# Rework of the adaLN column production into staged PE fill work, with paired-head attention scores and a new bank and event schedule in the gate loop

A Trainium2 kernel in Tile, reviewed for correctness before it was run.

## The reference

~~~python
import math
import jax, jax.numpy as jnp
from jax import lax
import numpy as np
D_MODEL = 1024
BATCH = 1
SEQ = 256
DEPTH = 1
ATT_HEADS = 8
HEAD_DIM = 64
ATT_WIDTH = ATT_HEADS * HEAD_DIM
MOBA_BLOCK = 256
MOBA_TOPK = 3
Q_CHUNK = 64
ATT_SCALE = 1.0 / math.sqrt(HEAD_DIM)
SSM_WIDTH = D_MODEL // 2
SSM_GROUP = 16
SSM_GROUPS = SSM_WIDTH // SSM_GROUP
SSM_STATE = 64
DT_MIN = 1e-3
DT_MAX = 1e-1
D_FF = 2816
N_ADA = 9
EPS = 1e-6
NEG = -1e30
IN_SPLITS = [ATT_WIDTH, 2 * ATT_WIDTH, 3 * ATT_WIDTH, 3 * ATT_WIDTH + SSM_WIDTH,
             3 * ATT_WIDTH + SSM_WIDTH + D_MODEL]
IN_COLS = 3 * ATT_WIDTH + SSM_WIDTH + 2 * D_MODEL
kernel_name = "hybrid_moba_s5_macaron_adaln"
def rmsnorm(x, g):
    xf = x.astype(jnp.float32)
    y = xf * lax.rsqrt(jnp.mean(xf * xf, axis=-1, keepdims=True) + EPS)
    return (y * g.astype(jnp.float32)).astype(x.dtype)
def modulate(h, shift, scale):
    return h * (1.0 + scale[:, None, :]) + shift[:, None, :]
def swiglu(h, w_gu, w_down):
    g, u = jnp.split(h @ w_gu, 2, axis=-1)
    return (jax.nn.silu(g) * u) @ w_down
def alibi_slopes():
    return jnp.asarray([2.0 ** (-8.0 * (h + 1) / ATT_HEADS) for h in range(ATT_HEADS)],
                       dtype=jnp.float32)
def moba_attention(q, k, v):
    bsz, s = q.shape[0], q.shape[1]
    nb = -(-s // MOBA_BLOCK)
    s_pad = nb * MOBA_BLOCK
    n_sel = min(MOBA_TOPK, nb)
    pad = ((0, 0), (0, s_pad - s), (0, 0), (0, 0))
    q, k, v = [jnp.pad(t, pad).transpose(0, 2, 1, 3) for t in (q, k, v)]
    kb = k.reshape(bsz, ATT_HEADS, nb, MOBA_BLOCK, HEAD_DIM)
    vb = v.reshape(bsz, ATT_HEADS, nb, MOBA_BLOCK, HEAD_DIM)
    kmean = jnp.mean(kb.astype(jnp.float32), axis=3)
    slopes = alibi_slopes()[None, :, None, None]
    bi = jnp.arange(bsz)[:, None, None]
    hi = jnp.arange(ATT_HEADS)[None, :, None]
    blk_ids = jnp.arange(nb)
    key_off = jnp.arange(MOBA_BLOCK)
    def chunk(ci):
        q0 = ci * Q_CHUNK
        own = q0 // MOBA_BLOCK
        qc = lax.dynamic_slice_in_dim(q, q0, Q_CHUNK, axis=2)
        tq = (q0 + jnp.arange(Q_CHUNK)).astype(jnp.float32)
        gate = jnp.einsum('bhqd,bhnd->bhqn', qc.astype(jnp.float32), kmean)
        gate = jnp.where(blk_ids < own, gate, NEG)
        _, sel = lax.top_k(gate, n_sel)
        scores, vals = [], []
        for j in range(n_sel):
            idx = sel[..., j]
            kj = kb[bi, hi, idx]
            vj = vb[bi, hi, idx]
            sj = jnp.einsum('bhqd,bhqkd->bhqk', qc, kj).astype(jnp.float32) * ATT_SCALE
            kpos = (idx[..., None] * MOBA_BLOCK + key_off).astype(jnp.float32)
            sj = sj - slopes * (tq[:, None] - kpos)
            sj = jnp.where(j < own, sj, NEG)
            scores.append(sj)
            vals.append(vj)
        ko = lax.dynamic_slice_in_dim(k, own * MOBA_BLOCK, MOBA_BLOCK, axis=2)
        vo = lax.dynamic_slice_in_dim(v, own * MOBA_BLOCK, MOBA_BLOCK, axis=2)
        so = jnp.einsum('bhqd,bhkd->bhqk', qc, ko).astype(jnp.float32) * ATT_SCALE
        dist = tq[:, None] - (own * MOBA_BLOCK + key_off).astype(jnp.float32)[None, :]
        so = jnp.where(dist >= 0, so - slopes * dist, NEG)
        scores.append(so)
        p = jax.nn.softmax(jnp.concatenate(scores, axis=-1), axis=-1).astype(v.dtype)
        p = p.reshape(bsz, ATT_HEADS, Q_CHUNK, n_sel + 1, MOBA_BLOCK)
        out = jnp.einsum('bhqk,bhkd->bhqd', p[..., n_sel, :], vo)
        for j in range(n_sel):
            out = out + jnp.einsum('bhqk,bhqkd->bhqd', p[..., j, :], vals[j])
        return out
    out = lax.map(chunk, jnp.arange(s_pad // Q_CHUNK))
    out = out.transpose(1, 0, 3, 2, 4).reshape(bsz, s_pad, ATT_WIDTH)
    return out[:, :s]
def s5_mixer(u, lam_re, lam_im, log_dt, b_re, b_im, c_re, c_im, d_skip, w_glu, b_glu):
    bsz, s, _ = u.shape
    f32 = jnp.float32
    uf = u.astype(f32)
    ug = uf.reshape(bsz, s, SSM_GROUPS, SSM_GROUP)
    lr, li = lam_re.astype(f32), lam_im.astype(f32)
    dt = jnp.exp(log_dt.astype(f32))[:, None]
    mag = jnp.exp(lr * dt)
    ang = li * dt
    ab_re, ab_im = mag * jnp.cos(ang), mag * jnp.sin(ang)
    nr, ni = ab_re - 1.0, ab_im
    den = lr * lr + li * li
    f_re = (nr * lr + ni * li) / den
    f_im = (ni * lr - nr * li) / den
    br, bim = b_re.astype(f32), b_im.astype(f32)
    bb_re = f_re[..., None] * br - f_im[..., None] * bim
    bb_im = f_re[..., None] * bim + f_im[..., None] * br
    bu_re = jnp.einsum('bsgc,gpc->sbgp', ug, bb_re)
    bu_im = jnp.einsum('bsgc,gpc->sbgp', ug, bb_im)
    a_re = jnp.broadcast_to(ab_re, bu_re.shape)
    a_im = jnp.broadcast_to(ab_im, bu_im.shape)
    def combine(e1, e2):
        a1r, a1i, b1r, b1i = e1
        a2r, a2i, b2r, b2i = e2
        return (a2r * a1r - a2i * a1i,
                a2r * a1i + a2i * a1r,
                a2r * b1r - a2i * b1i + b2r,
                a2r * b1i + a2i * b1r + b2i)
    _, _, xr, xi = lax.associative_scan(combine, (a_re, a_im, bu_re, bu_im), axis=0)
    y = (jnp.einsum('sbgp,gcp->bsgc', xr, c_re.astype(f32))
         - jnp.einsum('sbgp,gcp->bsgc', xi, c_im.astype(f32)))
    y = y.reshape(bsz, s, SSM_WIDTH) + d_skip.astype(f32) * uf
    y = jax.nn.gelu(y)
    y = y * jax.nn.sigmoid(y @ w_glu.astype(f32) + b_glu.astype(f32))
    return y.astype(u.dtype)
def setup_inputs(seed: int = 0) -> dict:
    key = jax.random.key(seed)
    ks = jax.random.split(key, 32)
    n = lambda k, shape, s: jax.random.normal(k, shape, jnp.float32) * s
    L, D, G, P, C = DEPTH, D_MODEL, SSM_GROUPS, SSM_STATE, SSM_GROUP
    lam_im0 = jnp.pi * jnp.arange(P, dtype=jnp.float32)
    return {
        "x": n(ks[0], (BATCH, SEQ, D), 1.0),
        "c": n(ks[1], (BATCH, D), 1.0),
        "w_ada": n(ks[2], (L, D, N_ADA * D), D ** -0.5),
        "b_ada": n(ks[3], (L, N_ADA * D), 0.01),
        "norm_ffn1": 1.0 + n(ks[4], (L, D), 0.02),
        "w_ffn1_in": n(ks[5], (L, D, 2 * D_FF), D ** -0.5),
        "w_ffn1_out": n(ks[6], (L, D_FF, D), D_FF ** -0.5),
        "norm_mix": 1.0 + n(ks[7], (L, D), 0.02),
        "w_in": n(ks[8], (L, D, IN_COLS), D ** -0.5),
        "lam_re": -0.5 + n(ks[9], (L, G, P), 0.01),
        "lam_im": lam_im0 + n(ks[10], (L, G, P), 0.01),
        "log_dt": jax.random.uniform(ks[11], (L, G), jnp.float32,
                                     math.log(DT_MIN), math.log(DT_MAX)),
        "ssm_b_re": n(ks[12], (L, G, P, C), (2 * C) ** -0.5),
        "ssm_b_im": n(ks[13], (L, G, P, C), (2 * C) ** -0.5),
        "ssm_c_re": n(ks[14], (L, G, C, P), (2 * P) ** -0.5 * 4.0),
        "ssm_c_im": n(ks[15], (L, G, C, P), (2 * P) ** -0.5 * 4.0),
        "ssm_d": n(ks[16], (L, SSM_WIDTH), 1.0),
        "w_glu": n(ks[17], (L, SSM_WIDTH, SSM_WIDTH), SSM_WIDTH ** -0.5),
        "b_glu": n(ks[18], (L, SSM_WIDTH), 0.01),
        "w_br_att": n(ks[19], (L, ATT_WIDTH, D), ATT_WIDTH ** -0.5),
        "w_br_ssm": n(ks[20], (L, SSM_WIDTH, D), SSM_WIDTH ** -0.5),
        "w_out": n(ks[21], (L, D, D), D ** -0.5),
        "norm_ffn2": 1.0 + n(ks[22], (L, D), 0.02),
        "w_ffn2_in": n(ks[23], (L, D, 2 * D_FF), D ** -0.5),
        "w_ffn2_out": n(ks[24], (L, D_FF, D), D_FF ** -0.5),
        "norm_final": 1.0 + n(ks[25], (D,), 0.02),
    }
def reference(x, c, w_ada, b_ada, norm_ffn1, w_ffn1_in, w_ffn1_out, norm_mix, w_in,
              lam_re, lam_im, log_dt, ssm_b_re, ssm_b_im, ssm_c_re, ssm_c_im, ssm_d,
              w_glu, b_glu, w_br_att, w_br_ssm, w_out, norm_ffn2, w_ffn2_in, w_ffn2_out,
              norm_final):
    bsz, s, _ = x.shape
    for l in range(DEPTH):
        ada = jax.nn.silu(c) @ w_ada[l] + b_ada[l]
        sh1, sc1, g1, sh2, sc2, g2, sh3, sc3, g3 = jnp.split(ada, N_ADA, axis=-1)
        h = modulate(rmsnorm(x, norm_ffn1[l]), sh1, sc1)
        x = x + 0.5 * g1[:, None, :] * swiglu(h, w_ffn1_in[l], w_ffn1_out[l])
        h = modulate(rmsnorm(x, norm_mix[l]), sh2, sc2)
        q, k, v, u, ga, gs = jnp.split(h @ w_in[l], IN_SPLITS, axis=-1)
        hd = (bsz, s, ATT_HEADS, HEAD_DIM)
        y_att = moba_attention(q.reshape(hd), k.reshape(hd), v.reshape(hd))
        y_ssm = s5_mixer(u, lam_re[l], lam_im[l], log_dt[l], ssm_b_re[l], ssm_b_im[l],
                         ssm_c_re[l], ssm_c_im[l], ssm_d[l], w_glu[l], b_glu[l])
        merged = (jax.nn.sigmoid(ga) * (y_att @ w_br_att[l])
                  + jax.nn.sigmoid(gs) * (y_ssm @ w_br_ssm[l]))
        x = x + g2[:, None, :] * (merged @ w_out[l])
        h = modulate(rmsnorm(x, norm_ffn2[l]), sh3, sc3)
        x = x + 0.5 * g3[:, None, :] * swiglu(h, w_ffn2_in[l], w_ffn2_out[l])
    return rmsnorm(x, norm_final)
_first_inputs = setup_inputs
def setup_inputs(seed=0):
    import zlib
    import numpy as np
    out = dict(_first_inputs(seed))
    spreads = {}
    factors = {}
    for name, (base, spread) in spreads.items():
        noise = np.random.default_rng([zlib.crc32(name.encode()), seed]).standard_normal(out[name].shape)
        drawn = base * np.exp(spread * noise) if base else spread * noise
        out[name] = __import__('jax').numpy.asarray(drawn.astype(out[name].dtype))
    for name, factor in factors.items():
        out[name] = (out[name] * factor).astype(out[name].dtype)
    return out
_narrow_inputs = setup_inputs
def setup_inputs(seed=0):
    out = dict(_narrow_inputs(seed))
    wider = {'b_ada': 5.4,
     'norm_ffn1': 7.7,
     'norm_mix': 9.7,
     'lam_re': 12.0,
     'b_glu': 12.0,
     'norm_ffn2': 8.77,
     'norm_final': 3.15}
    for name, times in wider.items():
        mean = out[name].mean()
        out[name] = (mean + times * (out[name] - mean)).astype(out[name].dtype)
    return out
_drawn_inputs = setup_inputs
def setup_inputs(seed=0):
    import zlib
    import numpy as np
    out = dict(_drawn_inputs(seed))
    spreads = {}
    factors = {}
    for name, (base, spread) in spreads.items():
        noise = np.random.default_rng([zlib.crc32(name.encode()), seed]).standard_normal(out[name].shape)
        drawn = base * np.exp(spread * noise) if base else spread * noise
        out[name] = __import__('jax').numpy.asarray(drawn.astype(out[name].dtype))
    for name, factor in factors.items():
        out[name] = (out[name] * factor).astype(out[name].dtype)
    return out
~~~

## The kernel before

This version passed the check below.

Parts that the change does not touch are left out, as marked.

~~~python
import math
from collections import deque
from contextlib import ExitStack
import concourse.bass as bass
import concourse.tile as tile
from concourse import mybir
from concourse._compat import with_exitstack
from concourse.masks import make_identity
F32 = mybir.dt.float32
F32R = mybir.dt.float32r
I32 = mybir.dt.int32
AF = mybir.ActivationFunctionType
ALU = mybir.AluOpType
S = 256
D = 1024
FF = 2816
KD = D // 128
NPAIR = FF // 256
HEADS = 8
SCALE = 0.125
EPS = 1e-6
MAGIC = 12582912.0
NC4 = S // 4
NRAW = 4
LATE = 6
NSPLIT = 5
AHEAD = 4
FILL_DELAY = 4
PUMP = 1
MIX_ADA = (0, 0, 1, 1, 1, 1, 1, 1, 1, 1, 1, 1, 1, 1)
HOLD = 3
RAWS = 2
KTILES = 7
WARM = (10, 0, 2, 2, 4)
HOOKS = ((3, 6, 7, 9), (6, 9, 10, 11))
ORDERED = 2
E_ = mybir.EngineType
MAN = None
STREAMED = ("h_hi", "h_lo", "big0", "big1", "ssm_L", "ssm_Pr", "ssm_Pi")
FILL = (
# ... lines 41 to 46 left out
PADW = 32
WN = 128
@with_exitstack
def kernel_body(ctx, tc, T, out):
    nc = tc.nc
    parts = {}
    def part(name):
        parts[name] = ctx.enter_context(tc.tile_pool(name=name, bufs=1))
# ... lines 55 to 62 left out
    part("str0").tile([128, PAD0 // 4], F32, name="pad0")
# ... lines 64 to 68 left out
    part("wts").tile([128, PADW // 4], F32, name="padw")
    place.update(w_hi="wts", w_lo="wts")
    pool = part("pool")
    class Const:
        def tile(self, shape, dt, name):
            return parts[place.get(name, "const")].tile(shape, dt, name=name)
    const = Const()
    psum = ctx.enter_context(tc.tile_pool(name="psum", bufs=1, space=bass.MemoryType.PSUM))
    def bank(i):
        return psum.tile([128, 512], F32, tag=f"bank{i}", name=f"bank{i}")
    def sb(tag, shape, dt=F32, bufs=1, name=None):
        return parts[place.get(tag, "pool")].tile(shape, dt, tag=tag, name=name or tag, bufs=bufs)
    x, w_ada, w_in = T["x"], T["w_ada"][0], T["w_in"][0]
    NFF = FF // 128
# ... lines 83 to 133 left out
    def ffn_units(w_gu, w_down, first, spread):
# ... lines 135 to 142 left out
        for kind, a in ffn_plan(first) + [("out", o) for o in range(NFF - HOLD, NFF)]:
# ... lines 144 to 149 left out
            elif a % 2 == 0:
                units.append(lambda a=a: row_unit(w_down, a))
        total, put, room = len(spread), 0, len(units) - 5
        for n, u in enumerate(units):
            u()
# ... lines 155 to 163 left out
    def quarter_units(w, n):
        for j in range(n):
            add_unit(
                [4, 512], [(slice(None), w[:, j * 512:(j + 1) * 512].rearrange("(k p) c -> p k c", p=128))],
                [lambda r: r[:, :, 0:256], lambda r: r[:, :, 256:512]],
            )
    def v_units():
        for j in range(2):
            add_unit(
                [4, 512], [(slice(None), w_in[j * 512:(j + 1) * 512, 1024:1536].rearrange("(k p) c -> p k c", p=128))],
                [lambda r: r[:, 0:2, :], lambda r: r[:, 2:4, :]],
            )
    for n, c0 in enumerate((0, 256, 512, 768, 1536, 1792)):
# ... lines 177 to 189 left out
    ffn_units(T["w_ffn2_in"][0], T["w_ffn2_out"][0], 0, [(8, j) for j in range(4)])
    state = {"loaded": 0, "split": 0, "q": 0, "bank": 3}
    done = set()
    raw_tiles = {}
    split_tiles = {}
    acc = {}
    pe_fill = deque()
    def load():
        while state["loaded"] < len(raw_items) and (state["loaded"] < NRAW or state["loaded"] - NRAW in done):
            i = state["loaded"]
            a, b = raw_items[i][1]
            r = sb("raw", [128, 2048], bufs=NRAW)[:, 0:a * b].rearrange("p (a b) -> p a b", a=a)
            for cs, src in raw_items[i][2]:
                nc.sync.dma_start(out=r[:, :, cs], in_=src)
            raw_tiles[i] = r
            state["loaded"] += 1
    def consume_ada(i):
        v, j = raw_items[i][3:]
# ... lines 208 to 211 left out
        for k in range(2):
            cs = csil[:, 2 * j + k, 0:1]
            if j == 0 and k == 0:
                nc.vector.tensor_scalar(a, r[:, k, :], cs, None, op0=ALU.mult)
            else:
                nc.vector.scalar_tensor_tensor(out=a, in0=r[:, k, :], scalar=cs, in1=a, op0=ALU.mult, op1=ALU.add)
        if j == 3:
# ... lines 219 to 222 left out
    def run_ada(i):
        while i < len(raw_items) and raw_items[i][0] == "a" and i not in done:
            consume_ada(i)
            finish(i)
            i += 1
    def split_hi(k):
        i, view = quanta[k]
        r = view(raw_tiles[i])
        a, b = r.shape[1:]
        hi = sb("w_hi", [128, 1024], F32R, bufs=NSPLIT)[:, 0:a * b].rearrange("p (a b) -> p a b", a=a)
        nc.scalar.copy(hi, r)
        state["split"] += 1
        return k, r, hi
    def split_lo(k, r, hi):
        i = quanta[k][0]
        a, b = r.shape[1:]
        lo = sb("w_lo", [128, 1024], F32R, bufs=NSPLIT)[:, 0:a * b].rearrange("p (a b) -> p a b", a=a)
        nc.vector.tensor_tensor(out=lo, in0=r, in1=hi.bitcast(F32), op=ALU.subtract)
        split_tiles[k] = (hi, lo)
        if k + 1 == len(quanta) or quanta[k + 1][0] != i:
            raw_tiles.pop(i)
            finish(i)
            run_ada(i + 1)
    def ensure_split(q):
        while state["split"] <= min(q, len(quanta) - 1) and quanta[state["split"]][0] in raw_tiles:
            split_lo(*split_hi(state["split"]))
    def fill(force=False):
        if pe_fill and (force or pe_fill[0][0] <= state["q"]):
            pe_fill.popleft()[1]()
    def nextq(ahead=AHEAD):
        q = state["q"]
        state["q"] += 1
        ensure_split(q + ahead)
        assert q in split_tiles
# ... lines 257 to 261 left out
    rows = [const.tile([n, 128], F32, name=f"rows{i}") for i, n in enumerate((8, 80, 56))]
    nc.sync.dma_start(out=rows[0], in_=T["c"].rearrange("o (k p) -> (o k) p", p=128))
    xn = [sb(f"ssm_G{t}", [128, D]) for t in range(2)]
    for t in range(2):
        nc.sync.dma_start(out=xn[t], in_=x[0, t * 128:(t + 1) * 128, :])
    load()
    nc.gpsimd.dma_start(out=rows[1][0:72, :], in_=T["b_ada"].rearrange("o (k p) -> (o k) p", p=128))
    nc.gpsimd.dma_start(out=rows[1][72:80, :], in_=T["norm_ffn1"].rearrange("o (k p) -> (o k) p", p=128))
    def small_loads():
        r0 = 0
        for nm in ("lam_re", "lam_im"):
            nc.gpsimd.dma_start(out=rows[2][r0:r0 + 16, :], in_=T[nm][0].rearrange("(i g) p -> i (g p)", g=2))
            r0 += 16
        for nm, n in (("norm_mix", 8), ("norm_ffn2", 8), ("ssm_d", 4), ("b_glu", 4)):
            nc.gpsimd.dma_start(out=rows[2][r0:r0 + n, :], in_=T[nm].rearrange("o (k p) -> (o k) p", p=128))
            r0 += n
        nc.gpsimd.dma_start(out=ldt2, in_=T["log_dt"].rearrange("o (i g) -> (o g) i", g=2))
    ones = const.tile([128, 128], F32, name="ones")
    nc.vector.memset(ones, 1.0)
    one1 = ones[:, 0:1]
    mhalf = const.tile([128, 2], F32, name="mhalf")
    nc.vector.memset(mhalf, -0.5)
    ident = const.tile([128, 128], F32, name="ident")
    make_identity(nc, ident)
    csil = const.tile([128, KD, 32], F32, name="csil")
    nc.gpsimd.memset(csil, 0.0)
    xT = const.tile([128, KD, S], F32, name="xT")
    ldt2 = const.tile([2, 16], F32, name="ldt2")
    sel = const.tile([2, 2, 64], F32, name="sel")
    cols0 = const.tile([128, 80], F32, name="cols0")
    cols = const.tile([128, 56], F32, name="cols")
    bada = cols0[:, 0:72].rearrange("p (v k) -> p v k", k=KD)
    ldt = const.tile([128, 16], F32, name="ldt")
    norm_cols = {1: cols0[:, 72:80], 4: cols[:, 32:40], 7: cols[:, 40:48]}
    hbglu = const.tile([128, 4], F32, name="hbglu")
    dq = const.tile([128, 16], F32, name="dq")
    lam_r, lam_i = cols[:, 0:16], cols[:, 16:32]
    def small_inputs():
        p = bank(7)
        nc.tensor.transpose(p[:, 0:56], rows[2], ident[0:56, 0:56])
        nc.tensor.matmul(p[:, 64:80], sel.rearrange("k a b -> k (a b)"), ldt2, start=True, stop=True)
        nc.vector.tensor_copy(cols, p[:, 0:56])
        nc.vector.tensor_copy(ldt, p[:, 64:80])
        nc.vector.tensor_scalar(hbglu, cols[:, 52:56], 0.5, None, op0=ALU.mult)
        dv = dq.rearrange("p (j n) -> p j n", n=4)
        for n in range(4):
            nc.scalar.copy(dv[96:128, :, n], cols[32 * n:32 * n + 32, 48:52])
    ada = {v: const.tile([128, KD], F32, name=f"ada{v}") for v in range(9)}
    def ada_cols(v, p, ks):
        o, b = ada[v][:, ks], bada[:, v, ks]
        if v in norm_cols:
            nc.vector.scalar_tensor_tensor(out=o, in0=p, scalar=1.0, in1=b, op0=ALU.add, op1=ALU.add)
            nc.vector.tensor_tensor(out=o, in0=o, in1=norm_cols[v][:, ks], op=ALU.mult)
        else:
            nc.vector.tensor_tensor(out=o, in0=p, in1=b, op=ALU.add)
            if v % 3 == 2:
                nc.vector.tensor_scalar(o, o, 0.5, None, op0=ALU.mult)
    def ada_done(v):
        a = acc.pop(v)
        def do_cols():
            p = bank(state["bank"])
            for q in range(4):
                nc.tensor.matmul(
                    p[32 * q:32 * q + 32, 0:256], ones[:, 0:32], a[:, q * 256:(q + 1) * 256], start=True, stop=True,
                    tile_position=(0, 32 * q),
                )
            rs = sb("ada_rows", [128, 256])
            nc.scalar.copy(rs, p[:, 0:256])
            for n in range(2):
                nc.tensor.matmul(
                    p[:, 256 + n:264:2], rs[:, n * 128:(n + 1) * 128], ident[:, ::32], start=True, stop=True
                )
            ada_cols(v, p[:, 256:264], slice(0, KD))
        pe_fill.append((state["q"] + FILL_DELAY, do_cols))
    block_sb = {}
    def ada_block_mm(b):
        i = 2 * b
        r = raw_tiles.pop(i)
        p = bank(7)
        for k in range(KD):
            q = 32 * (k % 4)
            nc.tensor.matmul(
                p[q:q + 32, 0:256], csil[:, k, :], r[:, k, :], start=(k < 4), stop=(k >= 4), tile_position=(0, q)
            )
        finish(i)
        a = sb("acc", [128, 256], bufs=2)
        nc.scalar.copy(a, p[:, 0:256])
        block_sb[b] = a
    def ada_block_cols(b):
        a = block_sb.pop(b)
        p = bank(7)
        for n in range(2):
            nc.tensor.matmul(p[:, n:n + 1], a[:, n * 128:(n + 1) * 128], one1, start=True, stop=True)
        ks = slice(b, b + 1)
        ada_cols(1, p[:, 0:1], ks)
        ada_cols(0, p[:, 1:2], ks)
    def rstd_of(sums):
        r = sb("rstd", [128, 4], bufs=2)
        nc.vector.tensor_scalar(r[:, 0:2], sums, 1.0 / D, EPS, op0=ALU.mult, op1=ALU.add)
        nc.gpsimd.tensor_tensor(out=r[:, 2:4], in0=r[:, 0:2], in1=mhalf, op=ALU.pow)
        return r[:, 2:4]
    def rstd_rows(r, p):
        dg = sb("diag", [128, S])
        nc.vector.tensor_tensor(
            out=dg.rearrange("p (t c) -> p t c", t=2), in0=ident.unsqueeze(1).to_broadcast([128, 2, 128]),
            in1=r.unsqueeze(2).to_broadcast([128, 2, 128]), op=ALU.mult,
        )
        nc.tensor.matmul(p[:, 0:S], ones, dg, start=True, stop=True)
        return p[:, 0:S]
    def new_h():
        return sb("h_hi", [128, KD, S], F32R), sb("h_lo", [128, KD, S], F32R)
    def make_h(h, l, rb, ks):
        A, B = ada[3 * l + 1], ada[3 * l]
        pend = []
        def low():
# ... lines 377 to 380 left out
            )
        for k in ks:
            t = sb("h_t", [128, S], bufs=3)
            nc.vector.scalar_tensor_tensor(
                out=t, in0=xT[:, k, :], scalar=A[:, k:k + 1], in1=rb, op0=ALU.mult, op1=ALU.mult
            )
            nc.scalar.activation(h[0][:, k, :], t, AF.Identity, bias=B[:, k:k + 1])
            pend.append((k, t))
            if len(pend) > 1:
                low()
        while pend:
# ... lines 392 to 420 left out
    def square(g, sq):
        nc.scalar.activation(sq, xT[:, 2 * g:2 * g + 2, :], AF.Square)
    def token_sums(p, parts, first=True, last=True):
        for n, z in enumerate(parts):
            for t in range(2):
                nc.tensor.matmul(
                    p[:, t:t + 1], z[:, t * 128:(t + 1) * 128], one1, start=(first and n == 0 and t == 0),
                    stop=(last and n == len(parts) - 1 and t == 1),
                )
        return p[:, 0:2]
    def proj_tail(ob, ws, acts, gate, each):
# ... lines 432 to 439 left out
        add_to(sq[:, 0], sq[:, 3])
        return lambda: [sq[:, 0, n, :] for n in range(2)]
    def final_tail(ob, ws, acts, gate, each):
        total, sq = sb("silu", [128, 2, S]), sb("act_f", [128, 2, S])
        for g in range(2):
            tail_group(g, ob, ws, acts, gate)()
            square(g, sq if g else total)
            each(g)
        add_to(total, sq)
        with tc.manual_schedule():
            p = bank(2)
            for g in range(2, 4):
                add = tail_group(g, ob, ws, acts, gate)
                if g == 3:
                    token_sums(p, [total[:, n, :] for n in range(2)], True, False)
                add()
                sq = sb(f"a{g}", [128, 2, S])
# ... lines 457 to 460 left out
                if g == 2:
                    last = sq
            r = rstd_of(token_sums(p, [sq[:, n, :] for n in range(2)], False, True))
            each(2)
            each(3)
        return r
    XW = S + 2
    def raw_rows(l, first_tag):
        A, B = ada[3 * l + 1], ada[3 * l]
# ... lines 470 to 483 left out
        return xg, each
    def raw_pair(xg, bs, ahead=AHEAD, mid=None, late=None):
        w = [nextq(ahead)]
        if mid:
            mid()
        w.append(nextq(ahead))
        for k in range(KD):
            if late and k == LATE:
# ... lines 492 to 504 left out
    def evac_tile(g):
        return sb(("silu", "act_f")[g % 2], [128, 2, S])
    def ffn(h, gate, first, step, each, prepare=None, raw=None, final=False):
        acts = {}
        ng = 0 if first else 4
# ... lines 510 to 583 left out
    def small(name, shape=P16):
        return const.tile(list(shape), F32, name=name)
# ... lines 586 to 588 left out
    def stt(o, a, s, b, op0, op1):
        nc.vector.scalar_tensor_tensor(out=o, in0=a, scalar=s, in1=b, op0=op0, op1=op1)
    def ts1(o, a, s0, op0, s1=None, op1=None):
        if op1 is None:
            nc.vector.tensor_scalar(o, a, s0, None, op0=op0)
        else:
            nc.vector.tensor_scalar(o, a, s0, s1, op0=op0, op1=op1)
    def scratch(n):
        return [const.tile(P16, F32, name=f"scr{next(scr_n)}") for _ in range(n)]
    def exp_exact(o, a):
# ... lines 599 to 615 left out
        yield
        nc.vector.tensor_scalar(t.bitcast(I32), t.bitcast(I32), 23, None, op0=ALU.logical_shift_left)
        yield
        stt(o, p, 1.0, t, ALU.add, ALU.mult)
        yield
    PI_A = 3.140625
    PI_B = 0.0009670257568359375
    PI_C = 6.277114152908325e-07
# ... lines 624 to 655 left out
    def together(*gens):
        gens = list(gens)
        while gens:
            for g in list(gens):
                if next(g, gens) is gens:
                    gens.remove(g)
                else:
                    yield
    def cmul(o_r, o_i, a_r, a_i, b_r, b_i, tmp):
# ... lines 665 to 673 left out
    def csq(o_r, o_i, a_r, a_i):
# ... lines 675 to 678 left out
        tt(o_r, o_r, t, ALU.subtract)
    b_buf = sb("kT", [128, 3, 16, 16])
    b_raw, ptmp = [b_buf[:, 0], b_buf[:, 1]], b_buf[:, 2]
    pc_buf = sb("qT", [128, 4, 16, 16])
    pcs = [[pc_buf[:, 2 * i], pc_buf[:, 2 * i + 1]] for i in range(2)]
    c_raw = [sb(n, [128, 4, 2, 64]) for n in ("ssm_Pr", "ssm_Pi")]
# ... lines 685 to 693 left out
    def ssm_prep():
# ... lines 695 to 726 left out
        R = sb("ssm_R", [128, 16, NC4])
        yield
        yield
        nc.scalar.copy(R, bc(mag, NC4))
        nc.gpsimd.memset(R[:, :, 0:1], 0.0)
        ssm["R"] = R
        yield
        pw = pcs
        def place(dst, tau, srcs):
            for d, s in zip(dst, srcs):
                for g in range(2):
                    nc.scalar.copy(d[64 * g:64 * g + 64, :, tau, g, :], s[64 * g:64 * g + 64])
        cur = pw[0]
        yield from cmul(cur[0], cur[1], b_raw[0], b_raw[1], bc(f_r, 16), bc(f_i, 16), ptmp)
        for n in range(1, 4):
            nxt = pw[n % 2]
            yield from cmul(nxt[0], nxt[1], cur[0], cur[1], bc(a_r, 16), bc(a_i, 16), ptmp)
            place(Gp, 4 - n, cur)
            cur = nxt
            yield
        yield
        place(Gp, 0, cur)
        prep_ok[0] = False
        yield
        yield
        Cc = pcs[1]
        for i in range(2):
            p = bank(3)
            for j in range(4):
                nc.tensor.transpose(
                    p[:, j * 128:(j + 1) * 128], c_raw[i][:, j].rearrange("p a b -> p (a b)"), ident
                )
            pv = p.rearrange("p (i g c) -> p i g c", g=2, c=16)
            for g in range(2):
                rs = slice(64 * g, 64 * g + 64)
                for d in (Cc[i][rs], Cm[i][rs, :, g, :]):
                    nc.scalar.activation(d, pv[rs, :, g, :], AF.Copy, scale=-1.0 if i else 1.0)
            yield
        G = [sb(f"ssm_G{i}", [128, 16, 128]) for i in range(2)]
        for i in range(2):
            for q in range(4):
                p = bank(2 + q % 2)
                for n in range(4):
                    nc.tensor.transpose(
                        p[:, n * 128:(n + 1) * 128],
                        Gp[i][:, 4 * q + n].rearrange("p t g c -> p (t g c)"), ident,
                    )
                nc.scalar.copy(
                    G[i][:, 4 * q:4 * q + 4, :].rearrange("p a b -> p (a b)"), p
                )
# ... lines 777 to 793 left out
        for j in range(4):
            nc.tensor.transpose(p[:, j * 128:(j + 1) * 128], kt[:, j * 128:(j + 1) * 128], ident)
        yield
        L = ssm_L
        pq = p.rearrange("p (i c) -> p i c", c=32)
        k0 = sb("ssm_U", [128, 16, 32])
        hi = slice(96, 128)
        tt(k0[hi], ident[hi, 96:128].unsqueeze(1).to_broadcast([32, 16, 32]),
           dq[hi].unsqueeze(2).to_broadcast([32, 16, 32]), ALU.mult)
        tt(k0[hi], k0[hi], pq[hi], ALU.add)
        for t0 in range(4):
            rs = slice(32 * t0, 32 * t0 + 32)
            for t1 in range(t0, 4):
                s = 3 - (t1 - t0)
                src = k0[hi] if s == 3 else pq[32 * s:32 * s + 32]
                nc.scalar.copy(L[rs, :, t1, :], src)
        ssm["L"] = L
        yield
        H = [sb(f"big{i}", [128, 16, 4, 2, 16]) for i in range(2)]
# ... lines 813 to 834 left out
        E = [(si, co)]
# ... lines 836 to 857 left out
    dist = const.tile([128, S], F32, name="dist")
# ... lines 859 to 866 left out
    def prepare(kb, i):
        at = HOOKS[kb == 1]
        if i == at[0]:
            ada_block_mm(kb)
        if i == at[1]:
            ada_block_cols(kb)
            make_h(h, 0, rb0, (kb,))
        if i == at[2]:
            ensure_split(2 * kb)
        if i == at[3]:
            ensure_split(2 * kb + 1)
        if i > 2 and kb > 1:
            pump(1, True)
    start = ExitStack()
    start.enter_context(tc.manual_schedule())
    warm_p = bank(6)
    def warm(n):
        for _ in range(n):
            nc.tensor.matmul(warm_p[:, 0:WN], ones, ones[:, 0:1].to_broadcast([128, WN]), start=True, stop=True)
    warm(WARM[0])
    nc.scalar.activation(const.tile([128, 1], F32, name="act0"), one1, AF.Silu)
    colp = bank(7)
    nc.tensor.transpose(colp[:, 0:8], rows[0], ident[0:8, 0:8])
    nc.scalar.activation(csil[:, :, 0:1], colp[:, 0:8].unsqueeze(2), AF.Silu)
    ss = const.tile([128, 2], F32, name="ss0")
# ... lines 892 to 894 left out
    for t in range(2):
        nc.scalar.activation(sb("ssm_L", [128, D]), xn[t], AF.Square, accum_out=ss[:, t:t + 1])
        for k in range(KD):
            c0 = (k % 2) * S + t * 128
            nc.tensor.transpose(xb[k // 2][:, c0:c0 + 128], xn[t][:, k * 128:(k + 1) * 128], ident)
        warm(WARM[1 + t])
    x_copy(0, nc.vector.tensor_copy)
# ... lines 902 to 904 left out
    colp = bank(7)
    nc.tensor.transpose(colp[:, 0:80], rows[1], ident[0:80, 0:80])
    nc.vector.tensor_copy(cols0, colp[:, 0:80])
    ada_block_mm(0)
# ... lines 909 to 933 left out
    def pump(n, early=False):
        for _ in range(n):
            if prep_ok[0] or not early:
                next(prep, None)
    xg = []
    def raw_start(l, first_tag):
# ... lines 940 to 945 left out
    def norm_pair(total, b, bs):
# ... lines 947 to 949 left out
        def mid():
            nc.vector.tensor_tensor(
                out=dg.rearrange("p (t c) -> p t c", t=2), in0=ident.unsqueeze(1).to_broadcast([128, 2, 128]),
                in1=r.unsqueeze(2).to_broadcast([128, 2, 128]), op=ALU.mult,
            )
        def late():
            nc.tensor.matmul(p[:, 256:512], ones, dg, start=True, stop=True)
            nc.scalar.copy(rb, p[:, 256:512])
        raw_pair(xg, bs, 2, mid, late)
        turn.close()
        return rb
    total = ffn(h, ada[2], KTILES, step1, lambda: raw_start(1, 2), prepare=prepare)
    qT = sb("qT", [128, 4, S])
    qb = sb("rawb", [128, 8])
    pairs = [[bank(0), bank(1)], [bank(4), bank(5)], [bank(6), bank(7)]]
    raw_pair(xg, pairs[0], 2)
    rb = norm_pair(total, 2, pairs[1])
    for _ in prep:
        pass
    kT = sb("kT", [128, 4, S])
    attn_consts()
    def raw_evac(n):
        for c in range(2):
            j = 2 * n + c
            t = sb("act_f", [128, 2, S])[:, c, :]
            scaled(t, pairs[n][c], rb, qb, j)
            nc.scalar.activation((qT, kT)[j // 4][:, j % 4, :], t, AF.Identity, bias=qb[:, j:j + 1])
    raw_evac(0)
    raw_pair(xg, pairs[2])
    raw_evac(1)
    pairs.append([bank(0), bank(1)])
    raw_pair(xg, pairs[3])
    raw_evac(2)
    raw_evac(3)
    h = new_h()
    make_h(h, 1, rb, range(KD))
    vb = [bank(2), bank(3)]
    vt = [sb(f"v{t}", [128, 512]) for t in range(2)]
    for q in range(4):
        w = nextq()
        for kk in range(2):
            k = 2 * q + kk
            for t in range(2):
                ts = slice(t * 128, (t + 1) * 128)
                mm3(vb[t], (h[0][:, k, ts], h[1][:, k, ts]), (w[0][:, kk, :], w[1][:, kk, :]), k == 0, k == KD - 1)
    for t in range(2):
        nc.scalar.copy(vt[t], vb[t])
    U = sb("ssm_U", [128, 16, NC4 + 1])
    nc.gpsimd.memset(U[:, :, 0:1], 0.0)
    for j in range(4):
        p = bank(4 + j)[:, 0:S]
        tile_b(p, nextq(), h, KD)
        fill()
        pv = p.rearrange("p (c t) -> p t c", t=4)
        for n in range(4):
            for t in range(4):
                o = U[32 * t:32 * t + 32, 4 * j + n, 1:NC4 + 1]
                i_ = pv[32 * n:32 * n + 32, t, :]
                if t < 2:
                    nc.scalar.copy(o, i_)
                else:
                    nc.vector.tensor_copy(o, i_)
    S_b = {}
    def s_mm(f):
        S_b[f] = (bank(2), bank(3))
        for i in range(8):
            for n in range(2):
                nc.tensor.matmul(
                    S_b[f][n][:, i * 64:(i + 1) * 64], ssm["G"][n][:, 8 * f + i, :],
                    U[:, 8 * f + i, 0:NC4], start=True, stop=True,
                )
    Xs = {}
    scan_b = []
    def scan(f):
# ... lines 1024 to 1029 left out
        if f == 0:
            scan_b.append(sb("a3", [128, 2] + shp[1:]))
        b = scan_b[0][:, f]
        flat = lambda z: z.rearrange("p a b -> p (a b)")
        tt(a, Pr, sr, ALU.mult)
        tt(b, Pi, si, ALU.mult)
# ... lines 1036 to 1055 left out
    def y_mm(f, m):
# ... lines 1057 to 1060 left out
        for y in range(3):
            for n in range(4):
                i = 4 * jj + n
                ii = 8 * f + i
                if y < 2:
                    st, mv = ssm["H"][y][:, ii, t].rearrange("p g c -> p (g c)"), Xs[f][y][:, i, :]
                else:
                    st, mv = ssm["L"][:, ii, t, :], U[:, ii, 1:NC4 + 1]
                nc.tensor.matmul(
                    o[32 * n:32 * n + 32], st, mv, start=(y == 0), stop=(y == 2), tile_position=(0, 32 * n)
                )
    yg = {}
    def gelu(f):
        if f == 0:
            yt = sb("a2", [128, 4, S])
            yg.update({j: yt[:, j, :] for j in range(4)})
        for j in range(2):
            nc.scalar.activation(
                yg[2 * f + j].rearrange("p (c t) -> p t c", t=4),
                Y_b[f][:, j * S:(j + 1) * S].rearrange("p (t c) -> p t c", t=4), AF.Gelu_apprx_tanh,
            )
    at_s = []
    sc_b = {}
    pn = {}
    ya = []
    pv_b = {}
    def qk_mm(hd):
        j, o = hd // 2, 64 * (hd % 2)
        p = bank(0)
        sc_b[hd] = p
        nc.tensor.matmul(p[:, 0:128], qT[o:o + 64, j, 0:128], kT[o:o + 64, j, 0:128], start=True, stop=True)
        nc.tensor.matmul(p[:, 128:384], qT[o:o + 64, j, 128:256], kT[o:o + 64, j, :], start=True, stop=True)
    def softmax(hd):
        p = sc_b.pop(hd)
        bt = sb("at_bias", [128, S])
        nc.scalar.mul(bt, dist, -(2.0 ** -(hd + 1)) / SCALE)
        if not at_s:
            at_s.append(sb("a4", [128, 2, 512]))
        s = at_s[0][:, hd % 2, 0:384]
        st = sb("at_st", [128, 8], bufs=2)
        e = sb("at_e", [128, 384], bufs=2)
        regs = [(slice(0, 128), slice(128, 256)), (slice(128, 384), slice(0, 256))]
        for n, (r, b) in enumerate(regs):
            nc.vector.tensor_tensor_reduce(
                out=s[:, r], in0=bt[:, b], in1=p[:, r], scale=1.0, scalar=-3.0e38,
                op0=ALU.add, op1=ALU.max, accum_out=st[:, n:n + 1],
            )
        nc.vector.tensor_scalar(st[:, 2:4], st[:, 0:2], -SCALE, None, op0=ALU.mult)
        for n, (r, b) in enumerate(regs):
            nc.scalar.activation(
                e[:, r], s[:, r], AF.Exp, bias=st[:, 2 + n:3 + n], scale=SCALE, accum_out=st[:, 4 + n:5 + n]
            )
        nc.vector.reciprocal(st[:, 6:8], st[:, 4:6])
        for n, (r, b) in enumerate(regs):
            nc.vector.tensor_scalar(e[:, r], e[:, r], st[:, 6 + n:7 + n], None, op0=ALU.mult)
        pn[hd] = e
    pts = {}
    def p_t(hd):
        e = pn.pop(hd)
        p = bank(1)
        for n in range(3):
            nc.tensor.transpose(p[:, n * 128:(n + 1) * 128], e[:, n * 128:(n + 1) * 128], ident)
        t = sb(("silu", "act_f")[hd % 2], [128, 384])
        nc.scalar.copy(t[:, 0:256], p[:, 0:256])
        nc.scalar.copy(t[:, 256:384], p[:, 256:384])
        pts[hd] = t
    def pv_mm(hd):
        if hd % 2 == 0:
            return
        j = hd // 2
        p = bank(7)
        pv_b[j] = p
        if not ya:
            ya.extend(sb(n, [128, 4, S], F32R) for n in ("ssm_Pr", "ssm_Pi"))
        for n in range(2):
            for i in (hd - 1, hd):
                o = 64 * (i % 2)
                cs = slice(i * 64, i * 64 + 64)
                if n == 0:
                    nc.tensor.matmul(p[o:o + 64, 0:256], vt[0][:, cs], pts[i][:, 0:256], start=True, stop=False)
                else:
                    nc.tensor.matmul(p[o:o + 64, 128:256], vt[1][:, cs], pts.pop(i)[:, 256:384], start=False, stop=True)
        if hd % 2 == 1:
            pp = pv_b.pop(j)[:, 0:S]
            nc.scalar.copy(ya[0][:, j, :], pp)
            nc.vector.tensor_tensor(out=ya[1][:, j, :], in0=pp, in1=ya[0][:, j, :].bitcast(F32), op=ALU.subtract)
    s_mm(0)
    sg = [scan(0), scan(1)]
    gt = [sb(f"ssm_G{i}", [128, KD, S]) for i in range(2)]
    events = {}
    state["bank"] = 1
    def at(n, f, *a):
        events.setdefault(n, []).append((f, a))
    for hd in range(8):
        n = 2 * hd - (hd > 6)
        at(n, qk_mm, hd)
        at(n, softmax, hd)
        at(n + 1, p_t, hd)
        at(n + 2, pv_mm, hd)
    for n in range(3):
        at(n, lambda: next(sg[0], None))
        at(n + 2, lambda: next(sg[1], None))
    at(1, s_mm, 1)
    narrow = deque((f, m) for f in range(2) for m in range(8))
    at(12, gelu, 0)
    at(13, gelu, 1)
    for n in range(16):
        g, j = divmod(n, 8)
        p = bank(4 + n % 3)[:, 0:S]
        hi, lo = nextq()
        for k in range(KD):
            mm3(p, (hi[:, k, :], lo[:, k, :]), hk(h, k), k == 0, k == KD - 1)
            if n > 5 and k % 3 == 1 and narrow:
                y_mm(*narrow.popleft())
        nc.scalar.activation(gt[g][:, j, :], p, AF.Tanh, scale=0.5)
        for f, a in events.get(n, []):
            f(*a)
        fill()
    yy = (sb("h_hi", [128, KD, S], F32R), sb("h_lo", [128, KD, S], F32R))
    yh = [y[:, 0:4, :] for y in yy]
    ys = [y[:, 4:8, :] for y in yy]
    for j in range(4):
        nc.scalar.copy(yh[0][:, j, :], yg[j])
        nc.vector.tensor_tensor(out=yh[1][:, j, :], in0=yg[j], in1=yh[0][:, j, :].bitcast(F32), op=ALU.subtract)
    def glu():
        for q in range(2):
            p = bank(2 + q)
            w = nextq()
            tgs = sb(f"a{q}", [128, 2, S])
            for c in range(2):
                tile_b(p[:, c * S:(c + 1) * S], w, yh, 4, c * 128)
            for c in range(2):
                j = 2 * q + c
# ... lines 1194 to 1210 left out
    for q in range(4):
# ... lines 1212 to 1216 left out
        p3 = p.rearrange("p (a b) -> p a b", a=2)
        js = slice(2 * q, 2 * q + 2)
        mt = sb(f"a{3 + q % 2}", [128, 2, S])
        stt(mt, gt[1][:, js, :], 1.0, p3, ALU.add, ALU.mult)
        tt(m1[:, js, :], m1[:, js, :], mt, ALU.add)
        nc.scalar.copy(mg[0][:, js, :], m1[:, js, :])
        tt(mg[1][:, js, :], m1[:, js, :], mg[0][:, js, :].bitcast(F32), ALU.subtract)
    state["bank"] = 3
    ob = out_banks()
    for k in range(KD - HOLD):
        w = nextq()
        for j in range(KD):
            proj_mm(ob, w, (mg[0][:, k, :], mg[1][:, k, :]), j, k == 0, False)
        fill()
    while pe_fill:
        fill(True)
    ws = [nextq(ahead=NSPLIT - 1 - i) for i in range(HOLD)]
    ks = range(KD - HOLD, KD)
    each = raw_start(2, 0)
    turn.enter_context(tc.manual_schedule())
    total = proj_tail(ob, ws, [(mg[0][:, k, :], mg[1][:, k, :]) for k in ks], ada[5], each)
    fb = {}
    nc.sync.dma_start(out=rows[0], in_=T["norm_final"].rearrange("(k p) -> k p", p=128))
    nf = const.tile([128, KD], F32, name="nf")
    def final_gain():
        p = bank(3)
        nc.tensor.transpose(p[:, 0:KD], rows[0], ident[0:8, 0:8])
        nc.vector.tensor_copy(nf, p[:, 0:KD])
    pe_fill.append((state["q"] + 30, final_gain))
    def each(g):
        if g == 0:
            for t in range(2):
                for c in range(2):
                    fb[t, c] = bank((0, 1, 4, 5)[2 * t + c])
        for j in (2 * g, 2 * g + 1):
            z = sb("h_t", [128, S], bufs=3)
            nc.scalar.activation(z, xT[:, j, :], AF.Copy, scale=nf[:, j:j + 1])
            for t in range(2):
                nc.tensor.transpose(
                    fb[t, j // 4][:, (j % 4) * 128:(j % 4 + 1) * 128], z[:, t * 128:(t + 1) * 128], ident
                )
    h = new_h()
    rb = []
    def raw2(i, act):
        bg, bu = [bank(0), bank(1)], [bank(2), bank(3)]
        b = sb("rawc", [128, 4], bufs=2)
        raw_pair(xg, bg, 2 if i == 0 else AHEAD)
        if i == 0:
            rb.append(norm_pair(total, 6, bu))
        s, f = evac_tile(0), evac_tile(1)
        for c in range(2):
            scaled(s[:, c, :], bg[c], rb[0], b, c)
            nc.scalar.activation(s[:, c, :], s[:, c, :], AF.Silu, bias=b[:, c:c + 1])
# ... lines 1270 to 1277 left out
        if i == RAWS - 1:
            make_h(h, 2, rb[0], range(KD))
    r = ffn(h, ada[8], 0, fill, lambda: each, raw=raw2, final=True)
    for t in range(2):
        o = sb(("ssm_Pr", "ssm_Pi")[t], [128, D])
        for c in range(2):
            cs = slice(c * 512, (c + 1) * 512)
            if t:
                nc.scalar.activation(o[:, cs], fb[t, c], AF.Copy, scale=r[:, t:t + 1])
            else:
                nc.vector.tensor_scalar(o[:, cs], fb[t, c], r[:, t:t + 1], None, op0=ALU.mult)
            nc.sync.dma_start(out=out[0, t * 128:(t + 1) * 128, cs], in_=o[:, cs])
_INS = ["x", "c", "w_ada", "b_ada", "norm_ffn1", "w_ffn1_in", "w_ffn1_out", "norm_mix", "w_in",
# ... lines 1291 to 1293 left out
_OUTS = [((1, 256, 1024), "float32")]
def kernel(**inputs):
# ... lines 1296 to 1302 left out
    for name in _INS:
        a = _np.ascontiguousarray(inputs[name])
        arrays[f"in_{name}_dram"] = a
        args[name] = nc.dram_tensor(f"in_{name}_dram", a.shape, _mybir.dt.from_np(a.dtype), kind="ExternalInput").ap()
    outs = []
    for i, (shape, dtype) in enumerate(_OUTS):
        dt = _mybir.dt.from_np(_np.dtype(dtype))
        outs.append(nc.dram_tensor(f"out_{i}_dram", shape, dt, kind="ExternalOutput").ap())
# ... lines 1311 to 1315 left out
~~~

## The change

The change removes stalls of the tensor engine. The adaLN vector reduction, formerly one fill, becomes a sum step, a transpose step one weight quantum later and a small spacer transpose, so the PE need not wait at once for the ScalarE copy between them. Attention scores are computed for two heads together: their 64-row contractions alternate between the two halves of the array and land in separate PSUM banks (0 and 6), and the gate projections rotate over banks 4 and 5 only. Softmax, transpose and value products are rescheduled per head pair, and the SSM preparation and the final gain are shifted to suit.

~~~diff
--- before.py
+++ after.py
@@ -307,33 +307,40 @@
         for n in range(4):
             nc.scalar.copy(dv[96:128, :, n], cols[32 * n:32 * n + 32, 48:52])
     ada = {v: const.tile([128, KD], F32, name=f"ada{v}") for v in range(9)}
     def ada_cols(v, p, ks):
-        o, b = ada[v][:, ks], bada[:, v, ks]
+        o, b, g = ada[v][:, ks], bada[:, v, ks], norm_cols[v][:, ks] if v in norm_cols else None
+        if len(p.shape) == 3:
+            o, b, g = (z if z is None else z.rearrange("p (q n) -> p q n", n=2) for z in (o, b, g))
         if v in norm_cols:
             nc.vector.scalar_tensor_tensor(out=o, in0=p, scalar=1.0, in1=b, op0=ALU.add, op1=ALU.add)
-            nc.vector.tensor_tensor(out=o, in0=o, in1=norm_cols[v][:, ks], op=ALU.mult)
+            nc.vector.tensor_tensor(out=o, in0=o, in1=g, op=ALU.mult)
         else:
             nc.vector.tensor_tensor(out=o, in0=p, in1=b, op=ALU.add)
             if v % 3 == 2:
                 nc.vector.tensor_scalar(o, o, 0.5, None, op0=ALU.mult)
+    def spacer():
+        p = bank(state["bank"])
+        nc.tensor.transpose(p[:, 0:8], rows[0], ident[0:8, 0:8])
     def ada_done(v):
         a = acc.pop(v)
-        def do_cols():
+        def sums():
             p = bank(state["bank"])
             for q in range(4):
                 nc.tensor.matmul(
                     p[32 * q:32 * q + 32, 0:256], ones[:, 0:32], a[:, q * 256:(q + 1) * 256], start=True, stop=True,
                     tile_position=(0, 32 * q),
                 )
             rs = sb("ada_rows", [128, 256])
             nc.scalar.copy(rs, p[:, 0:256])
+            pe_fill.appendleft((state["q"] + 1, lambda: turn_rows(rs)))
+        def turn_rows(rs):
+            p = bank(state["bank"])
             for n in range(2):
-                nc.tensor.matmul(
-                    p[:, 256 + n:264:2], rs[:, n * 128:(n + 1) * 128], ident[:, ::32], start=True, stop=True
-                )
-            ada_cols(v, p[:, 256:264], slice(0, KD))
-        pe_fill.append((state["q"] + FILL_DELAY, do_cols))
+                nc.tensor.transpose(p[:, n * 128:n * 128 + 128], rs[:, n * 128:(n + 1) * 128], ident)
+            ada_cols(v, p[:, 0:256].rearrange("p (n q c) -> p q n c", n=2, q=4)[:, :, :, 0], slice(0, KD))
+            pe_fill.appendleft((state["q"] + 1, spacer))
+        pe_fill.append((state["q"] + FILL_DELAY, sums))
     block_sb = {}
     def ada_block_mm(b):
         i = 2 * b
         r = raw_tiles.pop(i)
@@ -748,8 +755,9 @@
         place(Gp, 0, cur)
         prep_ok[0] = False
         yield
         yield
+        yield
         Cc = pcs[1]
         for i in range(2):
             p = bank(3)
             for j in range(4):
@@ -993,8 +1001,9 @@
                 ts = slice(t * 128, (t + 1) * 128)
                 mm3(vb[t], (h[0][:, k, ts], h[1][:, k, ts]), (w[0][:, kk, :], w[1][:, kk, :]), k == 0, k == KD - 1)
     for t in range(2):
         nc.scalar.copy(vt[t], vb[t])
+    pe_fill.appendleft((0, spacer))
     U = sb("ssm_U", [128, 16, NC4 + 1])
     nc.gpsimd.memset(U[:, :, 0:1], 0.0)
     for j in range(4):
         p = bank(4 + j)[:, 0:S]
@@ -1083,14 +1092,17 @@
     sc_b = {}
     pn = {}
     ya = []
     pv_b = {}
-    def qk_mm(hd):
-        j, o = hd // 2, 64 * (hd % 2)
-        p = bank(0)
-        sc_b[hd] = p
-        nc.tensor.matmul(p[:, 0:128], qT[o:o + 64, j, 0:128], kT[o:o + 64, j, 0:128], start=True, stop=True)
-        nc.tensor.matmul(p[:, 128:384], qT[o:o + 64, j, 128:256], kT[o:o + 64, j, :], start=True, stop=True)
+    def qk_mm(j):
+        for i in range(2):
+            sc_b[2 * j + i] = bank(6 * i)
+        for c, r in ((slice(0, 128), slice(0, 128)), (slice(128, 384), slice(128, 256))):
+            for i in range(2):
+                o = 64 * i
+                nc.tensor.matmul(
+                    sc_b[2 * j + i][:, c], qT[o:o + 64, j, r], kT[o:o + 64, j, 0:r.stop], start=True, stop=True
+                )
     def softmax(hd):
         p = sc_b.pop(hd)
         bt = sb("at_bias", [128, S])
         nc.scalar.mul(bt, dist, -(2.0 ** -(hd + 1)) / SCALE)
@@ -1150,14 +1162,15 @@
     events = {}
     state["bank"] = 1
     def at(n, f, *a):
         events.setdefault(n, []).append((f, a))
-    for hd in range(8):
-        n = 2 * hd - (hd > 6)
-        at(n, qk_mm, hd)
-        at(n, softmax, hd)
-        at(n + 1, p_t, hd)
-        at(n + 2, pv_mm, hd)
+    for j in range(4):
+        n = 4 * j
+        at(n, qk_mm, j)
+        for i in range(2):
+            at(n, softmax, 2 * j + i)
+            at(n + 1 + i, p_t, 2 * j + i)
+            at(n + 3, pv_mm, 2 * j + i)
     for n in range(3):
         at(n, lambda: next(sg[0], None))
         at(n + 2, lambda: next(sg[1], None))
     at(1, s_mm, 1)
@@ -1165,9 +1178,9 @@
     at(12, gelu, 0)
     at(13, gelu, 1)
     for n in range(16):
         g, j = divmod(n, 8)
-        p = bank(4 + n % 3)[:, 0:S]
+        p = bank(4 + n % 2)[:, 0:S]
         hi, lo = nextq()
         for k in range(KD):
             mm3(p, (hi[:, k, :], lo[:, k, :]), hk(h, k), k == 0, k == KD - 1)
             if n > 5 and k % 3 == 1 and narrow:
@@ -1241,9 +1254,9 @@
     def final_gain():
         p = bank(3)
         nc.tensor.transpose(p[:, 0:KD], rows[0], ident[0:8, 0:8])
         nc.vector.tensor_copy(nf, p[:, 0:KD])
-    pe_fill.append((state["q"] + 30, final_gain))
+    pe_fill.append((state["q"] + 8, final_gain))
     def each(g):
         if g == 0:
             for t in range(2):
                 for c in range(2):
~~~

## The check

The check is the build for the chip, then a run in the instruction-level simulator with its race detector on. The run must end, and the outputs must be finite and agree with the reference within bounds. The ways it can end:

A. it passes
B. a data race: two accesses to the same memory (SBUF, PSUM or DRAM) that nothing orders, a PSUM bank conflict among them
C. a semaphore race: a wait that different increments can meet, or an increment or clear that is not ordered with a wait and can change what the wait sees
D. deadlock or hang: instructions wait on each other for ever, whether the build finds the cycle, the simulator stops, or the run times out
E. NaN or inf turns up in an output or on the way
F. wrong values: finite, but they differ from the reference by more than the check allows
G. a read of memory that was never written or still holds another tile's data, or an access out of bounds
H. the build refuses the kernel: no space, an operand or instruction that the hardware rules do not allow, or a check of the builder such as low-precision accumulation
I. the chip stops the program with an error

## The review, before the run

**adaLN layout.** `sums` leaves `rs[32q + r, n*128 + m]` equal to the column sum of channel `q*256 + n*128 + m`, for every r below 32. `turn_rows` transposes each half, so `p[m, n*128 + 32q]` holds that value. The view `"p (n q c) -> p q n c"` with c = 32, taken at `[:, :, :, 0]`, is [128, 4, 2] with k = 2q + n. The outputs use `"p (q n) -> p q n"`, which gives the same k. Every column read has been written. The block path still passes a 2-D `p[:, 0:1]` and skips the rearrange. The conditional in the first line of `ada_cols` covers only `g`. Safe.

**`ada_rows`, one buffer.** `rs` now lives from `sums` to `turn_rows`. `sums` puts `turn_rows` at the front with `appendleft`, so no second `sums` can come between. Only the spacer at `(0, spacer)` can be placed ahead of it, and that spacer does not touch `rs`.

**Late adaLN vectors.** Each vector now needs two fills instead of one, plus a spacer.
- Counting mix quanta (8 q/k, 4 v, 4 u, 16 gates, AHEAD 4), vector 5 is queued at 12 with threshold 16. It is summed at the last u tile and turned at gate n=0 in bank 1.
- - Vector 7 is summed at n=7 and turned at n=8. Vector 6 is summed at n=15.
- `while pe_fill: fill(True)` drains everything before `ada[5]` and `raw_start(2, 0)` are used; pushed entries are popped by the same loop.
- - In the two FFNs the last item sits at least five units (ten quanta) before the end, leaving room for two more fills. The FFN loop is not shown, so this deserves the least trust: an unserved `turn_rows` would leave `ada[3]` or `ada[8]` unwritten. `final_gain` at +8 no longer sits in front of the queue until +30.

**Spacer.** It reads `rows[0]`, loaded with `c` at the start and later with `norm_final`; both are initialised. The later DMA into `rows[0]` gets an ordinary WAR wait, with no cycle. Its bank has no reader, as `warm_p` had none.

**Banks in the gate loop.** Bank 0 and bank 6 hold scores, bank 1 holds `p_t` and fills, 2 and 3 hold `S_b`, 4 and 5 hold gates, 7 holds `pv`. `Y_b` is not shown. Before the change 0, 1, 4, 5, 6 and 7 were all in use here, so it almost certainly sits in 2 or 3. `bank(4 + n % 2)` frees bank 6, whose last holder was u tile j=2, already copied to `U`.

**Row tiles.** Different row tiles must not write one bank together, by the PSUM page of the Trainium skill. Here row 0 writes bank 0 and row 64 writes bank 6. Both matmuls into a given bank use the same row tile. Slices and operands equal the old ones (`0:r.stop` is 128, then 256).

**Events.** Head pair j starts at n = 4j; `p_t` comes at n+1 and n+2, `pv_mm` at n+3, last at 15, inside `range(16)`. `at_e` and `at_st` have two buffers and hold exactly one pair; the next pair's softmax is at n+4. `silu` and `act_f` each hold one `pts` tile until n+3, and the next is written at n+5.

**`ssm_Pr`/`ssm_Pi` reuse.** `ya` is now first written at n=3 rather than 4, while `sg[1]` still steps at 3 and 4. If those steps read `Pr`, the copy into `ya` waits for the old tile's release. The scan needs neither `ya` nor bank 7, so there is no cycle. The old order already placed `pv_mm(1)` before the third step.

**`final_gain` at +8.** Two `raw2` calls consume eight quanta, so it fires no earlier than after the second, when `bu` in bank 3 should be evacuated. The `turn` manual schedule was closed in `norm_pair`.

**Extra `yield` in prep.** It only delays; `for _ in prep` drains the rest before `kT` is reallocated. A prep bank held across a yield can delay a fill but creates no cycle.

**Numerics.** A transpose replaces an identity-column matmul; no rounding is added.

Chances: A 81, B 3, C 1, D 6, E 1, F 2, G 4, H 2, I 0.

Forecast: A.

## The result

The version passed the check. It also gave the right result on a Trainium2 chip.

## Which parts matter

Each of these was run through the same check:

- the change without its part at lines 311 to 314 (from `o, b = ada[v][:, ks], bada[:, v, ks]`) of the kernel before: passed the check

## Why

The change passed the check and gave the right result on a chip. One run with a part left out exists; everything else below is argued from the code.

**The column order.** In `sums`, the matmul for quadrant q puts the sums of `a[:, q * 256:(q + 1) * 256]` into partitions 32q to 32q+31. `turn_rows` transposes each 128-column half n, so column `n*128 + 32q` of the new bank holds channel block k = 2q + n. The view `"p (n q c) -> p q n c"` at `[:, :, :, 0]` walks q outside and n inside, which is exactly k = 0 to 7. A view left in n, q order would give block 1 the values of block 2 and so on: finite and wrong (not run).

**The reshape in `ada_cols`.** The version with the old four lines of `ada_cols` also passed. There a [128, 8] output meets a [128, 4, 2] input. Both sides list the eight blocks in the same order, so the reshape of `o`, `b` and `g` does not decide the result. The order of the view does.

**One `ada_rows` buffer.** `sums` writes `rs`, and `turn_rows` reads it in a later fill. `pe_fill.appendleft` puts `turn_rows` at the head, so the next vector's `sums` stays behind it. With `append`, a second queued `sums` could come between. Its write of `rs` would then precede in code the read by the first `turn_rows`. That could stall or break the build (not run).

**The queue is emptied.** Before the mix tail, `while pe_fill:` also takes what the fills push themselves, so the sums, the transpose and the spacer all run before `ada[5]` is read. For the FFNs the matching lines are left out; the pass shows that it suffices.

**Two heads at once.** Head 2j contracts partitions 0 to 63 and head 2j+1 partitions 64 to 127, so their matmuls are different row tiles. The PSUM page of the Trainium skill says such writes into one bank and quadrant collide when they overlap. `bank(6 * i)` gives each head its own bank, and both column ranges of a bank come from the same row tile. One bank of 512 columns could not hold both heads' 384 columns each, and letting both row tiles write in one bank would put that rule at risk (not run).

**Two gate banks instead of three.** `gt` reuses the tags `ssm_G0` and `ssm_G1`, which `s_mm(1)` still reads. In code order the tanh of trip 0 comes first and `s_mm(1)` follows among the events of trip 1; the tanh waits for the release after that read. Gate trip 1 uses bank 5, so trip 2 is the first to return to bank 4, and `s_mm(1)` stands before it in the code. `s_mm(1)` needs banks 2 and 3, `U` and the old `G`, none of which gate trip 2 supplies. With one gate bank, trip 1 would wait for that tanh before `s_mm(1)` appears in the code, and the result would rest on reordering (not run).

**Head-pair buffers.** `at_e` and `at_st` have two slots, one pair's worth. Pair j is transposed at 4j+1 and 4j+2, before the next softmax at 4j+4. `pts` is used at 4j+3, before `silu` is written again at 4j+5.

**Not settled.** No run isolates the spacers, the extra `yield`, or the move of `final_gain` from 30 to 8. Whether any of them is needed, or only saves time, is open.

## On a chip

This version also gave the right result on a Trainium2 chip, which agrees with the simulator pass. Row tiles of two heads can run together there, and the skill's PSUM page says simultaneous writes of different row tiles to one bank and quadrant raise an error or give wrong sums; the code keeps them apart with banks 0 and 6. Whether the spacers and later fills save time is not shown.

## The review in hindsight

The forecast was right. The step that carried most weight was the column count: "The view `"p (n q c) -> p q n c"` with c = 32, taken at `[:, :, :, 0]`, is [128, 4, 2] with k = 2q + n." The run with the old `ada_cols` supports this, since the shapes differ there while the element order agrees. The queue argument for `rs` and the separate banks for the two row tiles were also closed by lines of code.

One real gap remains. The review says that `bank(4 + n % 2)` "frees bank 6" and checks the bank's last holder, but not what a shorter rotation does to the gate loop. The first tanh writes `gt[0]` in the slot that `s_mm(1)` still reads one trip later, so the number of gate banks is a safety margin. Counting it shows that two banks are enough for this wait and that gate trip 2 is the first to return to bank 4. The statement was true, but this suspicion was never raised.

## What to carry to other kernels

When a reduction is split over a transpose, write each value's channel as a formula of partition and column and compare the order in which the view walks it; in the one run here the check passed with matching order and differing shapes, which does not show that shapes may differ in general. When matmuls on different row tiles are interleaved, check that no two of them can write one PSUM bank and quadrant at the same time; here each row tile has its own bank.
